# A change to a kernel

A Trainium2 kernel in raw Bass. Each change is traced through the code before it is run; then its result is given, and at the end why.

## The inputs

From the reference program:

~~~python
D_MODEL = 1024
BATCH = 1
SEQ = 512
DEPTH = 2
DEC_BATCH = 1
DEC_SEQ = 64
PAST_LEN = 256
CHUNK = 64
N_A = DEPTH // 2
N_B = DEPTH - N_A
A_HEADS = 16
Q_LORA = 384
KV_LORA = 256
NOPE_DIM = 64
ROPE_DIM = 32
V_DIM = 64
QK_DIM = NOPE_DIM + ROPE_DIM
ROPE_THETA = 10000.0
Q_BLOCK = 128
B_HEADS = 16
B_HEAD_DIM = D_MODEL // B_HEADS
LEFT_CHUNKS = 8
B_WINDOW = LEFT_CHUNKS * CHUNK
REL_CLIP = 128
P_HEADS = 8
N_KEYS = 128
N_EXPERTS = N_KEYS * N_KEYS
P_DKEY = 128
P_HALF = P_DKEY // 2
P_TOPK = 16
PEER_BLOCK = 128
NEG = -1e30
kernel_name = "yoco_mla_band_peer_stream_step"
_drawn_inputs = setup_inputs
def setup_inputs(seed: int = 0) -> dict:
    key = jax.random.key(seed)
    ks = iter(jax.random.split(key, 48))
    def nrm(shape, scale):
        return jax.random.normal(next(ks), shape, jnp.float32) * scale
    def gain(shape):
        return 1.0 + nrm(shape, 0.05)
    D = D_MODEL
    b_cache = min(B_WINDOW, PAST_LEN)
    return {
        "x_prompt": nrm((BATCH, SEQ, D), 1.0),
        "x_sample": nrm((DEC_BATCH, DEC_SEQ, D), 1.0),
        "c_prompt": nrm((BATCH, D), 1.0),
        "c_sample": nrm((DEC_BATCH, D), 1.0),
        "cache_a_ckv": nrm((N_A, DEC_BATCH, PAST_LEN, KV_LORA), 1.0),
        "cache_a_krope": nrm((N_A, DEC_BATCH, PAST_LEN, ROPE_DIM), 1.0),
        "cache_b_k": nrm((DEC_BATCH, b_cache, B_HEADS, B_HEAD_DIM), 1.0),
        "cache_b_v": nrm((DEC_BATCH, b_cache, B_HEADS, B_HEAD_DIM), 1.0),
        "ada_w": nrm((DEPTH, D, 6 * D), 0.5 * D ** -0.5),
        "ada_b": nrm((DEPTH, 6 * D), 0.02),
        "norm_mix_w": gain((DEPTH, D)),
        "norm_ffn_w": gain((DEPTH, D)),
        "a_w_in": nrm((N_A, D, Q_LORA + KV_LORA + ROPE_DIM), D ** -0.5),
        "a_q_lora_norm": gain((N_A, Q_LORA)),
        "a_kv_lora_norm": gain((N_A, KV_LORA)),
        "a_w_uq": nrm((N_A, Q_LORA, A_HEADS * QK_DIM), Q_LORA ** -0.5),
        "a_w_ukv": nrm((N_A, KV_LORA, A_HEADS * (NOPE_DIM + V_DIM)), KV_LORA ** -0.5),
        "a_q_norm": gain((N_A, QK_DIM)),
        "a_k_norm": gain((N_A, QK_DIM)),
        "a_w_o": nrm((N_A, A_HEADS * V_DIM, D), (A_HEADS * V_DIM) ** -0.5),
        "kv_ada_w": nrm((D, 2 * D), 0.5 * D ** -0.5),
        "kv_ada_b": nrm((2 * D,), 0.02),
        "kv_norm_w": gain((D,)),
        "b_w_kv": nrm((D, 2 * B_HEADS * B_HEAD_DIM), D ** -0.5),
        "b_k_norm": gain((B_HEAD_DIM,)),
        "b_w_q": nrm((N_B, D, B_HEADS * B_HEAD_DIM), D ** -0.5),
        "b_q_norm": gain((N_B, B_HEAD_DIM)),
        "b_rel_bias": nrm((N_B, B_HEADS, 2 * REL_CLIP + 1), 0.5),
        "b_w_o": nrm((N_B, B_HEADS * B_HEAD_DIM, D), (B_HEADS * B_HEAD_DIM) ** -0.5),
        "p_w_q": nrm((DEPTH, D, P_HEADS * P_DKEY), D ** -0.5),
        "p_subkeys": nrm((DEPTH, P_HEADS, 2, N_KEYS, P_HALF), P_HALF ** -0.5),
        "p_u": nrm((DEPTH, N_EXPERTS, D), D ** -0.5),
        "p_v": nrm((DEPTH, N_EXPERTS, D), P_HEADS ** -0.5),
    }
def setup_inputs(seed=0):
    import zlib
    import numpy as np
    out = dict(_drawn_inputs(seed))
    spreads = {}
    factors = {'cache_a_krope': 3.75,
     'norm_ffn_w': 2.802,
     'a_q_lora_norm': 8.0,
     'a_q_norm': 8.0,
     'a_k_norm': 8.0,
     'b_q_norm': 8.0,
     'b_rel_bias': 2.943}
    for name, (base, spread) in spreads.items():
        noise = np.random.default_rng([zlib.crc32(name.encode()), seed]).standard_normal(out[name].shape)
        drawn = base * np.exp(spread * noise) if base else spread * noise
        out[name] = __import__('jax').numpy.asarray(drawn.astype(out[name].dtype))
    for name, factor in factors.items():
        out[name] = (out[name] * factor).astype(out[name].dtype)
    return out
~~~

## The kernel

This version passes the check below. Parts that the changes do not touch are left out, as marked.

~~~python
from contextlib import ExitStack
import numpy as np
import concourse.bass as bass
from concourse import mybir
F32 = mybir.dt.float32
U32 = mybir.dt.uint32
ALU = mybir.AluOpType
ACT = mybir.ActivationFunctionType
AX = mybir.AxisListType
D = 1024
C = D // 128
SEQ = 512
DEC = 64
PAST = 256
CHUNK = 64
HEADS = 16
# ... lines 17 to 21 left out
QK = NOPE + ROPE
VD = 64
LAT = Q_LORA + KV_LORA + ROPE
BD = 64
REL = 128
PH = 8
# ... lines 28 to 33 left out
TILES = 5
PT = SEQ // 128
ROWS = [128] * PT + [DEC]
MODS = 14
# ... lines 38 to 46 stand in the diff
STRIDE = 32
# ... lines 48 to 50 left out
FIRST = 4
STRIP = 512
ORDER = [PT] + list(range(PT))
GATES = [0, 1, 1, 1, 1, 2, 3, 3, 3, 3]
# ... lines 55 to 60 left out
def build(nc, a, o):
    ctx = ExitStack()
    with ctx:
        def sb(name, n, parts=128, dt=F32):
            return ctx.enter_context(nc.sbuf_tensor(name, [parts, n], dt))
        sem_names = {}
        def sem(name):
            if name not in sem_names:
                sem_names[name] = ctx.enter_context(nc.semaphore(name))
            return sem_names[name]
        X = sb("X", TILES * D)
        G = sb("G", 2 * D)
        A = sb("A", 43936)
# ... lines 74 to 86 left out
        P = ctx.enter_context(nc.psum_tensor("P", [128, 8, 512], F32))
        xt = [X[:, t * D:(t + 1) * D] for t in range(TILES)]
        G_mix, G_ffn = G[:, 0:D], G[:, D:2 * D]
# ... lines 90 to 107 left out
        xn = A[:, 31520:32544]
# ... lines 109 to 131 left out
        gate = [A[:, 43680 + 128 * b:43808 + 128 * b] for b in range(2)]
# ... lines 133 to 139 stand in the diff
        past_kr = A[:, 30784:30784 + 2 * ROPE].rearrange("p (b n) -> p b n", b=2)
        w_in = matrix(0, LAT, C)
        w_uq = matrix(C * LAT, HEADS * QK, 3)
        w_ukv = matrix(9984, 2 * D, 2)
        lat = A[:, 14368:15040]
        latT = [A[:, at:at + 640].rearrange("p (c n) -> p c n", c=5) for at in (15040, 15680)]
# ... lines 146 to 156 left out
        modTv = modT[:, :].rearrange("p (s j c) -> p s j c", s=2, j=MODS)
        gainv = gain[:, :].rearrange("p (s n c) -> p s n c", s=2, n=5)
        normv = normw[:, :].rearrange("p (n c) -> p n c", n=5)
        SHIFT = {"mix0": 0, "ffn0": 3, "mix1": 6, "ffn1": 9, "kv": 12}
# ... lines 161 to 167 stand in the diff
                norms.append(("mid", ORDER[stage - MIDDLE]))
# ... lines 169 to 198 stand in the diff
        def emptied(kind, i, x):
            if kind == "xn":
                return ("half_modulated", i + 1) if x == 0 else ("hT_ready", norm_at["mix0", ORDER[i]] + 1)
            name, parts = {"keys": ("k_copied", 2), "values": ("v_copied", 2), "lat": ("lat_copied", 2), "latT": ("latents_copied", 2),
# ... lines 203 to 206 left out
        mod_dram = scratch("mod_scratch", 2, MODS, D)
# ... lines 208 to 217 left out
        def mods_of(lo, hi):
            if lo < 1:
# ... lines 220 to 230 stand in the diff
            if not has_middle(stage):
# ... lines 232 to 241 left out
        def row_slot(u, i):
# ... lines 243 to 245 left out
            b, turn = i % (V_SLOTS + U_SLOTS), i // (V_SLOTS + U_SLOTS)
# ... lines 247 to 265 left out
        def pull(side, n=1):
            for _ in range(n):
                next(side, None)
        block = ctx.enter_context(nc.Block())
        @block.sync
        def _(sp):
            def load(dst, src, name, **kw):
# ... lines 273 to 307 stand in the diff
            load(rope[:, :], a["rope"], "const_loaded")
            load(qkw[:, :], a["qkw"].partition_broadcast(128), "const_loaded")
            load(normv, a["norms"].rearrange("n (p c) -> p n c", c=C), "const_loaded")
            load(iota[:, :], a["iota"], "const_loaded")
# ... lines 312 to 328 stand in the diff
                def keys(g):
                    pair = C * u + g
                    if pair >= 2:
                        sp.wait_ge(sem("scores_ready"), 2 * (pair - 1))
# ... lines 333 to 381 left out
                for g in range(C):
                    if g + 2 < C:
                        keys(g + 2)
                    if g + 1 < C:
                        if layer == 1 and g + 2 < C:
# ... lines 387 to 397 stand in the diff
                    if c == 3:
                        sp.wait_ge(sem("out_chunks"), C)
                    elif c >= 4:
                        sp.wait_ge(sem("pq_chunks"), c - 3)
                    load(mid_ring[c % 4], a["p_w_q"][0].rearrange("(p c) n -> p c n", c=C)[:, c, :], f"mid{c % 4}_loaded")
                sp.wait_ge(sem("pq_multiplied"), 2)
            def projections_stored(blocks):
                sp.wait_ge(sem("vA_stored"), 16 * blocks)
# ... lines 406 to 410 left out
            def middle(i):
# ... lines 412 to 427 left out
                sp.wait_ge(sem("bkT_copied"), i + 1)
                load(kB_dram[0][:, :, rows_of(t)].rearrange("g p n -> p g n") if t < PT else kB_dram[1].rearrange("g p n -> p g n"),
                     kTst[:, :, 0:r], "kB_stored")
                sp.wait_ge(sem("bqT_copied"), i + 1)
                load(qB_dram[t, :, :, 0:r].rearrange("g p n -> p g n"), qTst[:, :, 0:r], "qB_stored")
                for name in ("bk_stored", "bv_stored", "vB_stored", "kB_stored", "qB_stored"):
# ... lines 434 to 441 stand in the diff
            load(o["bv_s"][0:PAST - DEC, :], a["past_v"][DEC:PAST, :], "kept_past_stored")
            for u in range(1, UNITS):
                layer, k = place(u)
                if k == 1:
                    sp.wait_ge(sem("mixed"), u)
# ... lines 447 to 479 left out
        def _(pe):
# ... lines 481 to 486 left out
            def turn_norm(kind, t):
                r, b0 = ROWS[t], NORM_BANK[kind]
                pe.wait_ge(sem("xn_ready"), norm_at[kind, t] + 1)
                for c in range(C):
                    ins = pe.transpose(P[:, b0 + c // 4, (c % 4) * 128:(c % 4) * 128 + r], xn[0:r, c:D:C], ident[0:r, 0:r])
                ins.then_inc(sem("xn_turned"), 1)
# ... lines 493 to 503 stand in the diff
                    for c in (2 * h, 2 * h + 1):
# ... lines 505 to 507 left out
                    ins.then_inc(sem("ada_used"), 1)
                    yield
            def block_rows(n):
                kind, k = KEYS_A[n]
                return ROWS[k] if kind == "new" else 128
            def bank(*use):
                for last in before[use]:
                    name, count = emptied(*last)
# ... lines 516 to 519 left out
            def multiply_keys(n, half):
                r = block_rows(n)
                if n < 2:
                    pe.wait_ge(sem("past_lat_loaded"), 32)
# ... lines 524 to 531 stand in the diff
                ins.then_inc(sem("keys_multiplied"), 1)
            def multiply_values(n, half):
                r, b = block_rows(n), bank("values", n, half)
                for c in range(2):
                    ins = pe.matmul(P[0:r, b, :], latents_of(n, c), w_ukv[:, c, D + 512 * half:D + 512 * half + 512], start=(c == 0), stop=(c == 1))
                ins.then_inc(sem("v_multiplied"), 1)
# ... lines 538 to 544 stand in the diff
                ins.then_inc(sem("xn_turned" if half else "half_turned"), 1)
            def multiply_latents(i, x):
                t = ORDER[i]
                r, (lo, hi) = ROWS[t], ((0, Q_LORA), (Q_LORA, LAT))[x]
                pe.wait_ge(sem("hT_ready"), norm_at["mix0", t] + 1)
                pe.wait_ge(sem("w_in_loaded"), 16)
# ... lines 551 to 554 left out
            def turn_latents(i, x):
                r = ROWS[ORDER[i]]
                pe.wait_ge(sem("latents_normed"), i + 1)
                b = bank("latT", i, x)
                for n, c in enumerate(((0, 1, 2), (3, 4))[x]):
                    ins = pe.transpose(P[:, b, n * 128:n * 128 + r], lat[0:r, c * 128:(c + 1) * 128], ident[0:r, 0:r])
                ins.then_inc(sem("latents_turned"), 1)
            def multiply_queries(i, x):
                r = ROWS[ORDER[i]]
                pe.wait_ge(sem("w_uq_loaded"), 16)
                pe.wait_ge(sem("latents_copied"), 2 * i + 2)
                b = bank("q", i, x)
                for c in range(3):
                    ins = pe.matmul(P[0:r, b, 0:384], latT[i % 2][:, c, 0:r], w_uq[:, c, 384 * x:384 * x + 384], start=(c == 0), stop=(c == 2))
                ins.then_inc(sem("q_multiplied"), 1)
# ... lines 570 to 573 left out
            def turn_queries(i):
                pe.wait_ge(sem("q_normed"), i + 1)
                for x in range(4):
                    turn_heads("qT", x, qn_r, ROWS[ORDER[i]], bank("qT", i, x), "q_turned")
            def turn_keys(n):
# ... lines 579 to 585 stand in the diff
                multiply_keys(n, 1)
                yield
                for half in range(2):
# ... lines 589 to 604 stand in the diff
                        multiply_queries(now, x)
                    if x % 2 == 1:
                        yield
                if new:
# ... lines 609 to 634 stand in the diff
                        pe.wait_ge(sem(name), k + 1)
                for i in range(HEADS + 3):
                    n = u * HEADS + i
                    if i < HEADS:
                        pair = n // 2
                        pe.wait_ge(sem(f"keys{pair % 2}_loaded"), keys_loaded(pair))
# ... lines 641 to 774 left out
            def middle(i):
# ... lines 776 to 799 left out
# ... lines 800 to 813 stand in the diff
                    pull(steps.get(x, iter(())))
            pe.wait_ge(sem("qT_copied"), 4 * TILES)
            pe.wait_ge(sem("keysT_copied"), 4 * len(KEYS_A))
# ... lines 817 to 843 left out
        def _(act):
# ... lines 845 to 864 left out
            def block(n):
                kind, k = KEYS_A[n]
                return (0, k) if kind == "new" and k < PT else (1, k if kind == "past" else 2)
            def block_rows(n):
                kind, k = KEYS_A[n]
                return ROWS[k] if kind == "new" else 128
            def copy_raw_keys(n, half):
                r = block_rows(n)
                act.wait_ge(sem("keys_multiplied"), 2 * n + half + 1)
                if n and not half:
                    act.wait_ge(sem("keys_turned"), 4 * n)
                act.copy(kn_r.rearrange("p (h e) -> p h e", h=HEADS)[0:r, 8 * half:8 * half + 8, 0:NOPE],
                         P[0:r, bank_of("keys", n, half), :].rearrange("p (h e) -> p h e", h=8)).then_inc(sem("k_copied"), 1)
            def square_keys(n):
                r = block_rows(n)
# ... lines 880 to 887 stand in the diff
# ... lines 888 to 890 left out
                for half in range(2):
                    act.wait_ge(sem("v_multiplied"), 2 * n + half + 1)
                    act.copy(Vst[0:r, 512 * half:512 * half + 512], P[0:r, bank_of("values", n, half), :]).then_inc(sem("v_copied"), 1)
                act.wait_ge(sem("v_copied"), 2 * n + 2)
                store(vA_dram[s][:, 0:r, b, :].rearrange("g p n -> p g n"), Vst[0:r, :].rearrange("p (g n) -> p g n", g=C), "vA_stored")
            def modulate_rows(i, half):
# ... lines 897 to 907 left out
            def rms_keys(n):
                r = block_rows(n)
                act.wait_ge(sem("keys_squares_summed"), n + 1)
                act.activation(stat[0:r, 48:64], stat[0:r, 32:48], ACT.Sqrt, scale=1.0 / QK, bias=eps[0:r, :]).then_inc(sem("keys_rms"), 1)
            def copy_keys(n):
                r, (s, b) = block_rows(n), block(n)
                for x in range(4):
                    half = x // 2
# ... lines 916 to 923 stand in the diff
                        act.wait_ge(sem("keysT_copied"), 4 * n + x + 1)
# ... lines 925 to 932 stand in the diff
                    act.wait_ge(sem("latents_multiplied"), 2 * i + x + 1)
                    act.copy(lat[0:r, lo:hi], P[0:r, bank_of("lat", i, x), 0:hi - lo]).then_inc(sem("lat_copied"), 1)
            def rms_latents(i):
                r = ROWS[ORDER[i]]
                act.wait_ge(sem("lat_copied"), 2 * i + 2)
                act.activation(T1[0:r, 0:Q_LORA], lat[0:r, 0:Q_LORA], ACT.Square, accum_out=stat[0:r, 2:3])
                step(act.activation(T1[0:r, Q_LORA:Q_LORA + KV_LORA], lat[0:r, Q_LORA:Q_LORA + KV_LORA], ACT.Square, accum_out=stat[0:r, 3:4]))
                act.activation(stat[0:r, 4:5], stat[0:r, 2:3], ACT.Sqrt, scale=1.0 / Q_LORA, bias=eps[0:r, :])
                act.activation(stat[0:r, 5:6], stat[0:r, 3:4], ACT.Sqrt, scale=1.0 / KV_LORA, bias=eps[0:r, :]).then_inc(sem("latents_rms"), 1)
            def copy_latents(i):
# ... lines 943 to 950 left out
            def copy_raw_queries(i, x):
                r = ROWS[ORDER[i]]
                act.wait_ge(sem("q_multiplied"), 4 * i + x + 1)
                if i and x == 0:
                    act.wait_ge(sem("q_turned"), 4 * i)
                act.copy(qn_r[0:r, 384 * x:384 * x + 384], P[0:r, bank_of("q", i, x), 0:384]).then_inc(sem("q_copied"), 1)
# ... lines 957 to 963 stand in the diff
                act.wait_ge(sem("q_squares_summed"), i + 1)
                act.activation(stat[0:r, 80:96], stat[0:r, 64:80], ACT.Sqrt, scale=1.0 / QK, bias=eps[0:r, :]).then_inc(sem("q_rms"), 1)
            def copy_queries(i):
                t = ORDER[i]
                r = ROWS[t]
                for x in range(4):
# ... lines 970 to 976 stand in the diff
                        act.wait_ge(sem("qT_copied"), 4 * i + x + 1)
                        store(qA_dram[t, 8 * half:8 * half + 8, :, 0:r].rearrange("h p n -> p h n"), staged[half][0:QK, :, 0:r], f"qA{half}_stored")
            def project(n):
                now, ahead = n - 2, n - 1
# ... lines 981 to 1015 left out
# ... lines 1016 to 1024 stand in the diff
# ... lines 1025 to 1138 left out
            def project_rest():
                for n in range(EARLY, len(KEYS_A)):
                    yield from project(n)
            def choose_exps(k):
# ... lines 1143 to 1152 stand in the diff
                    pull(steps.get(x, iter(())))
# ... lines 1154 to 1177 left out
        def _(dve):
# ... lines 1179 to 1182 left out
            def divide(kind, t):
                r, i = ROWS[t], norm_at[kind, t]
                dve.wait_ge(sem("rms_ready"), i + 1)
                step(dve.reciprocal(stat[0:r, 6:7], stat[0:r, 1:2]))
                dve.tensor_scalar(xn[0:r, :], xt[t][0:r, :], stat[0:r, 6:7], None, ALU.mult).then_inc(sem("xn_ready"), 1)
# ... lines 1188 to 1211 left out
# ... lines 1212 to 1218 stand in the diff
                dve.wait_ge(sem(name), 16 * 2 * turns)
                for kind in kinds:
                    for s in range(2):
                        ins = dve.scalar_tensor_tensor(gainv[:, s, NORM[kind], :], modTv[:, s, SCALE[kind], :], 1.0, normv[:, NORM[kind], :], ALU.add, ALU.mult)
                return ins
            def sum_key_squares(n):
                kind, k = KEYS_A[n]
# ... lines 1226 to 1234 left out
            def norm_keys(n):
                kind, k = KEYS_A[n]
                r = ROWS[k] if kind == "new" else 128
                kr = lat[0:r, 640:672] if kind == "new" else past_kr[:, n, :]
# ... lines 1239 to 1246 stand in the diff
                step(dve.tensor_tensor(kn[0:r, :, :], kn[0:r, :, :], bc(qkw[0:r, QK:2 * QK].unsqueeze(1), [r, HEADS, QK]), ALU.mult))
                tile = (k if k < PT else 2) if kind == "new" else k
                rotate(kn, r, tile).then_inc(sem("keys_normed"), 1)
            def norm_latents(i):
                r = ROWS[ORDER[i]]
                dve.wait_ge(sem("latents_rms"), i + 1)
                step(dve.reciprocal(stat[0:r, 4:6], stat[0:r, 4:6]))
                dve.scalar_tensor_tensor(lat[0:r, 0:Q_LORA], lat[0:r, 0:Q_LORA], stat[0:r, 4:5], rows_r[0:r, 0:Q_LORA], ALU.mult, ALU.mult)
                dve.scalar_tensor_tensor(lat[0:r, Q_LORA:640], lat[0:r, Q_LORA:640], stat[0:r, 5:6], rows_r[0:r, Q_LORA:640], ALU.mult, ALU.mult)\
                   .then_inc(sem("latents_normed"), 1)
            def sum_query_squares(i):
                r = ROWS[ORDER[i]]
                dve.wait_ge(sem("q_squared"), i + 1)
                dve.tensor_reduce(stat[0:r, 64:80], T1[0:r, 0:HEADS * QK].rearrange("p (h e) -> p h e", h=HEADS), AX.X, ALU.add).then_inc(sem("q_squares_summed"), 1)
            def norm_queries(i):
                t = ORDER[i]
# ... lines 1263 to 1274 stand in the diff
                now, ahead = n - 2, n - 1
# ... lines 1276 to 1283 left out
                        gains(("mix0",), "mods0_loaded").then_inc(sem("mix_gains_ready"), 1)
# ... lines 1285 to 1292 left out
                yield
# ... lines 1294 to 1309 stand in the diff
                for i in range(HEADS + 1):
# ... lines 1311 to 1319 left out
                    if i < HEADS:
# ... lines 1321 to 1326 left out
                        else:
# ... lines 1328 to 1331 left out
                            dve.wait_ge(sem(f"strip{m % 4}_loaded"), 16 * (m // 4 + 1))
                            dve.tensor_tensor_reduce(probs[n % 2][0:r, 0:nk], P[0:r, n % 2, 0:nk], strips[m % 4][0:r, 0:nk], -1.0, -LOWEST,
                                                     ALU.add, ALU.min, peak).then_inc(sem("max_ready"), 1)
                    yield
                for _ in range(3):
                    yield
                dve.wait_ge(sem("out_chunks"), C * (u + 1))
                dve.wait_ge(sem("mix_gate_loaded"), 16 * (GATES[u] + 1))
                step(dve.tensor_tensor(xn[0:r, :].rearrange("p (b n) -> p b n", b=2), P[0:r, 4:6, :],
                                       G_mix[0:r, :].rearrange("p (b n) -> p b n", b=2), ALU.mult))
                dve.tensor_tensor(xt[t][0:r, :], xt[t][0:r, :], xn[0:r, :], ALU.add).then_inc(sem("mixed"), 1)
# ... lines 1343 to 1508 left out
            def middle(i):
# ... lines 1510 to 1523 left out
                yield from head_norm(r, i, "bq", 2, 64, qn_b, rows_r[:, 0:BD])
# ... lines 1525 to 1546 stand in the diff
                    pull(steps.get(x, iter(())))
# ... lines 1548 to 1587 left out
        def _(pool):
# ... lines 1589 to 1596 left out
            def gather_v(layer, k, i):
# ... lines 1598 to 1600 left out
                row, name, _ = row_slot(u, i)
# ... lines 1602 to 1614 left out
# ... lines 1615 to 1620 stand in the diff
                ckv, kr = (o["ckv_p"][128 * t:128 * t + 128, :], o["kr_p"][128 * t:128 * t + 128, :]) if t < PT else (o["ckv_s"], o["kr_s"])
                pool.dma_start(ckv, lat[0:r, Q_LORA:Q_LORA + KV_LORA]).then_inc(sem("lat_stored"), 16)
                pool.dma_start(kr, lat[0:r, 640:672]).then_inc(sem("lat_stored"), 16)
# ... lines 1624 to 1695 left out
~~~

## The check

Each version is built for the chip and then run in the instruction-level simulator with its race detector on. The run must end, and the outputs must be finite and agree with the reference within bounds. A version can fail by a data race, a semaphore race, a deadlock, NaN or inf, wrong values, a read of memory that it has not written, or a refusal by the build. The simulator fills memory that was never written with NaN and refuses most reads of bytes that still belong to an earlier tile. The race detector takes semaphore waits and drains, with what follows from them, as order. Queue order serves between TensorE's matmuls and transposes, except in the row-tile case below; on another engine it does not order a compute instruction's write after an earlier compute instruction's read, whatever the distance. It also counts as data races, when nothing orders them, two engines on one PSUM bank and 32-partition quadrant, reads included; two matmuls from different row tiles of one tiling mode into one bank and quadrant; and two Pool instructions in which different Q7 cores both read or both write the same 16 partitions, the cores being counted from each operand's start partition. A wait on an engine's compute instruction covers its earlier compute instructions. Most reads of SBUF or PSUM bytes last written under another tensor's name are refused, padding included.

## Change 1, to the kernel above

~~~diff
--- before.py
+++ after.py
@@ -38,9 +38,9 @@
 ADA_BLOCK = 512
 ADA_BLOCKS = MODS * D // ADA_BLOCK
 ADA_GROUPS = ADA_BLOCKS // 4
-PIECES = [2, 2, 4]
 EARLY = 3
-RAMP = ["llllllQlll" + "aal" * 7 + "a" * 7, "spsssss", "ccp" * 8 + "e" + "ccp" * 7 + "cp" * 5 + "e" + "cp" * 3,
+RAMP = ["llll" + "AAA" + "BBBB" + "AAAAA" + "BB" + "lBB" + "ClClClClCl" + "ll", "aalal" * 7 + "ll", "ssssLsLsL",
+        "ccp" * 8 + "e" + "ccp" * 6 + "cp" * 7 + "e" + "cp" * 3,
         "bdp" * 9 + "bbd" * 6 + "t" + "rdddrdddrdddrdddrdddr", "kkddh" * 8 + "f" + "kkddh" * 8 + "kkkfddhkkk" + "hhhh"]
 U_SLOTS = 4
 V_SLOTS = 8
@@ -133,7 +133,6 @@
         Y = P[:, 6:8, :]
         placed_row = P[:, 4:6, :].rearrange("p b n -> p (b n)")
         ada_w = [A[:, at:at + 4096].rearrange("p (q n) -> p q n", q=4) for at in (25920, 39712, 35616)]
-        late_w = [ada_w[2], ada_w[1]]
         csT = cs[:, :].rearrange("p (c s) -> p c s", c=C)
         first_mods, early_mods, late_mods = A[:, 30848:30848 + ADA_BLOCK], G[:, 0:2 * ADA_BLOCK], A[:, 33568:33568 + 2 * ADA_BLOCK]
         pastT = A[:, 30272:30784].rearrange("p (c n) -> p c n", c=2)
@@ -161,7 +160,7 @@
         SCALE = {k: v + 1 for k, v in SHIFT.items()}
         GATE = {"mix0": 2, "ffn0": 5, "mix1": 8, "ffn1": 11}
         NORM = {"mix0": 0, "mix1": 1, "ffn0": 2, "ffn1": 3, "kv": 4}
-        norms = [("mix0", t) for t in ORDER[:2]] + [("ffn0", ORDER[0])] + [("mix0", t) for t in ORDER[2:]]
+        norms = [("mix0", ORDER[0]), ("ffn0", ORDER[0])] + [("mix0", t) for t in ORDER[1:]]
         for stage in range(UNITS - 1):
             norms.append((f"ffn{(stage + 1) // TILES}", ORDER[(stage + 1) % TILES]))
             if MIDDLE <= stage < MIDDLE + TILES:
@@ -169,30 +168,33 @@
         norm_at = {x: i for i, x in enumerate(norms)}
         NORM_BANK = {"ffn0": 0, "mid": 0, "ffn1": 0}
         KEYS_A = [("past", 0), ("past", 1), ("new", PT)] + [("new", t) for t in range(PT)]
-        uses = []
-        for n in range(len(KEYS_A)):
+        def parts(kind, i, n):
+            return [(kind, i, x) for x in range(n)]
+        uses = parts("keys", 0, 2) + parts("values", 0, 2) + parts("keys", 1, 2)
+        uses += [("xn", 0, 0), ("values", 1, 0), ("xn", 0, 1), ("values", 1, 1)] + parts("lat", 0, 2) + parts("keysT", 0, 4)
+        uses += parts("latT", 0, 2) + parts("keysT", 1, 4) + parts("q", 0, 4) + parts("keys", 2, 2) + parts("values", 2, 2)
+        uses += parts("qT", 0, 4) + parts("keysT", 2, 4)
+        sample_uses = len(uses)
+        uses += parts("xn", 1, 2) + parts("lat", 1, 2) + parts("latT", 1, 2)
+        for n in range(EARLY, len(KEYS_A)):
             now, ahead = n - 2, n - 1
-            uses += [("keys", n, 0), ("keys", n, 1)]
-            if 0 <= ahead < TILES:
+            uses += parts("keys", n, 2)
+            if ahead < TILES:
                 uses += [("xn", ahead, 0), ("values", n, 0), ("xn", ahead, 1), ("values", n, 1)]
             else:
-                uses += [("values", n, 0), ("values", n, 1)]
+                uses += parts("values", n, 2)
             if now >= 2:
-                uses += [("qT", now - 1, x) for x in range(4)]
-            if 0 <= ahead < TILES:
-                uses += [("lat", ahead, 0), ("lat", ahead, 1)]
-            if now >= 0:
-                uses += [("q", now, x) for x in range(4)]
-            if 0 <= ahead < TILES:
-                uses += [("latT", ahead, 0), ("latT", ahead, 1)]
-            uses += [("keysT", n, x) for x in range(4)]
-            if now == 0:
-                uses += [("qT", 0, x) for x in range(4)]
-        uses += [("qT", TILES - 1, x) for x in range(4)]
+                uses += parts("qT", now - 1, 4)
+            if ahead < TILES:
+                uses += parts("lat", ahead, 2)
+            uses += parts("q", now, 4)
+            if ahead < TILES:
+                uses += parts("latT", ahead, 2)
+            uses += parts("keysT", n, 4)
+        uses += parts("qT", TILES - 1, 4)
         banks, before = {}, {}
         for i, x in enumerate(uses):
-            cycle = (4, 5, 6, 7) if i < uses.index(("qT", 0, 0)) else (4, 5) if x[:2] == ("qT", 0) else (6, 7)
-            banks[x] = cycle[i % len(cycle)]
+            banks[x] = i % 6 if i < sample_uses else 6 + i % 2
             before[x] = [y for y in uses[:i] if banks[y] == banks[x]][-1:]
         def bank_of(*use):
             return banks[use]
@@ -220,11 +222,17 @@
                 return first_mods
             return early_mods[:, ADA_BLOCK * (lo - 1):ADA_BLOCK * (hi - 1)] if lo < EARLY else late_mods[:, ADA_BLOCK * ((lo - EARLY) % 2):ADA_BLOCK * ((hi - EARLY - 1) % 2 + 1)]
         def mods_bank(g):
-            return 3 if g < EARLY else 6 + g % 2
+            return 6 + g % 2
         def piece_slot(p):
-            if p < 4 * EARLY:
-                return ada_w[p % 3], f"ada_w{p % 3}_loaded", 16 * (p // 3 + 1)
-            return late_w[p % 2], f"ada_w{p % 2}_loaded", 16 * (4 * EARLY // 3 + (p - 4 * EARLY) // 2 + 1)
+            slots = [q % 3 if q < 9 else 1 + (q + 1) % 2 for q in range(p + 1)]
+            return ada_w[slots[p]], f"ada_w{slots[p]}_loaded", 16 * slots.count(slots[p])
+        def ada_b(lo, hi, q):
+            return a["ada_b"].rearrange("(g q n) -> q g n", q=4, n=ADA_BLOCK)[q][lo:hi]
+        def mod_rows(lo, hi, q):
+            return mod_dram.rearrange("s j n -> s (j n)").rearrange("s (g q n) -> s q g n", q=4, n=ADA_BLOCK)[:, q, lo:hi, :]
+        def piece_rows(p):
+            g, c = p // 4, 2 * ADA_BLOCK * (p % 4)
+            return a["ada_w"][4 * g:4 * g + 4].rearrange("b p n -> p b n")[:, :, c:c + 2 * ADA_BLOCK]
         def has_middle(stage):
             return MIDDLE <= stage < MIDDLE + TILES
         def pulls(stage, m):
@@ -273,35 +281,22 @@
                 sp.dma_start(dst, src, **kw).then_inc(sem(name), 16)
             def rows_of(t):
                 return slice(t * 128, (t + 1) * 128)
-            ada_b = a["ada_b"].rearrange("(g q n) -> q g n", q=4, n=ADA_BLOCK)
-            mod_rows = mod_dram.rearrange("s j n -> s (j n)").rearrange("s (g q n) -> s q g n", q=4, n=ADA_BLOCK)
             def biases_of_mods(lo, hi, name):
                 for q in range(4):
                     load(mods_of(lo, hi)[32 * q:32 * q + 2, :].rearrange("s (g n) -> s g n", n=ADA_BLOCK),
-                         ada_b[q][lo:hi].partition_broadcast(2), name)
-            def pieces(lo, hi):
-                for p in range(lo, hi):
-                    if 3 <= p < 4 * EARLY:
-                        sp.wait_ge(sem("ada_used"), p - 2)
-                    elif p >= 4 * EARLY:
-                        sp.wait_ge(sem("ada_used"), p - 1)
-                    g, c = p // 4, 2 * ADA_BLOCK * (p % 4)
-                    dst, name, _ = piece_slot(p)
-                    load(dst, a["ada_w"][4 * g:4 * g + 4].rearrange("b p n -> p b n")[:, :, c:c + 2 * ADA_BLOCK], name)
-            def pass_mods(lo, hi, name, turn=1):
+                         ada_b(lo, hi, q).partition_broadcast(2), name)
+            def pass_mods(lo, hi, name):
                 sp.wait_ge(sem("mods_summed"), hi)
                 for q in range(4):
-                    load(mod_rows[:, q, lo:hi, :], mods_of(lo, hi)[32 * q:32 * q + 2, :].rearrange("s (g n) -> s g n", n=ADA_BLOCK), f"{name}_stored")
-                sp.wait_ge(sem(f"{name}_stored"), 16 * 4 * turn)
+                    load(mod_rows(lo, hi, q), mods_of(lo, hi)[32 * q:32 * q + 2, :].rearrange("s (g n) -> s g n", n=ADA_BLOCK), f"{name}_stored")
+                sp.wait_ge(sem(f"{name}_stored"), 16 * 4)
                 for s in range(2):
                     load(modTv[:, s, 2 * lo:2 * hi, :], mod_dram[s, 2 * lo:2 * hi, :].rearrange("j (p c) -> p j c", c=C), f"{name}_loaded")
             load(cT[:, 0:2 * C].rearrange("p (s c) -> p s c", s=2), a["c"].rearrange("s (p c) -> p s c", c=C), "c_loaded")
-            pieces(0, 3)
             sp.wait_ge(sem("cleared"), 4)
             biases_of_mods(0, 1, "biases_loaded")
             load(ident[:, :], a["ident"], "const_loaded")
             load(xt[PT][0:DEC, :], a["xs"], "xs_loaded")
-            pieces(3, 4)
             load(pastT, a["past_ckvT"].rearrange("(c p) n -> p c n", c=2), "past_lat_loaded")
             load(past_kr, a["past_kr"].rearrange("(b p) n -> p b n", b=2), "past_lat_loaded")
             load(w_ukv, a["w_ukv"].rearrange("(c p) n -> p c n", c=2), "w_ukv_loaded")
@@ -312,17 +307,12 @@
             load(masks[:, :], a["masks"], "const_loaded")
             load(rows_r[:, :], a["lora"].partition_broadcast(128), "const_loaded")
             load(w_in, a["w_in"].rearrange("(p c) n -> p c n", c=C), "w_in_loaded")
+            load(w_uq, a["w_uq"].rearrange("(c p) n -> p c n", c=3), "w_uq_loaded")
             pass_mods(0, 1, "mods0")
             biases_of_mods(1, EARLY, "biases_loaded")
-            pieces(4, 6)
-            load(w_uq, a["w_uq"].rearrange("(c p) n -> p c n", c=3), "w_uq_loaded")
+            biases_of_mods(EARLY, EARLY + 2, "biases_loaded")
             for t in range(PT):
                 load(xt[t], a["xp"][rows_of(t), :], "x_loaded")
-            pieces(6, 4 * EARLY)
-            pass_mods(1, EARLY, "mods1")
-            load(G_mix, mod_dram[1, GATE["mix0"], :].partition_broadcast(128), "mix_gate_loaded")
-            biases_of_mods(EARLY, EARLY + 2, "biases_loaded")
-            pieces(4 * EARLY, 4 * EARLY + 11)
             def attention(layer, k):
                 t, u = ORDER[k], unit(layer, k)
                 r, nk, s = ROWS[t], keys_of(t), seq_of(t)
@@ -387,11 +377,6 @@
                             biases(g + 2)
                         values(g + 1)
                     out_rows(g)
-                    if u == 0 and g == 0:
-                        pass_mods(EARLY, EARLY + 2, "mods2")
-                        biases_of_mods(EARLY + 2, ADA_GROUPS, "biases_loaded")
-                    if u == 0 and g < 5:
-                        pieces(4 * EARLY + 11 + g, 4 * EARLY + 12 + g)
             def rows_of_selection():
                 sp.wait_ge(sem("values_summed"), HEADS)
                 for c in range(C):
@@ -434,8 +419,9 @@
                     sp.wait_ge(sem(name), 16 * (i + 1))
                 sp.wait_ge(sem("mid_chunks"), n0 + 3 * C)
             projections_stored(3)
+            sp.wait_ge(sem("ada_used"), 7)
             attention(0, 0)
-            pass_mods(EARLY + 2, ADA_GROUPS, "mods2", 2)
+            sp.wait_ge(sem("ada_used"), 4 * ADA_GROUPS)
             load(skT, a["skT"][0], "skT_loaded")
             rows_of_selection()
             load(o["bk_s"][0:PAST - DEC, :], a["past_k"][DEC:PAST, :], "kept_past_stored")
@@ -493,11 +479,7 @@
             def mod_pieces(lo, hi):
                 for p in range(lo, hi):
                     g, h = p // 4, p % 4
-                    if h == 0 and 0 < g < EARLY:
-                        pe.wait_ge(sem("mods_summed"), g)
-                    elif h == 0 and g == EARLY:
-                        pe.wait_ge(sem("keysT_copied"), 4 * EARLY)
-                    elif h == 0 and g >= EARLY + 2:
+                    if h == 0 and g >= 2:
                         pe.wait_ge(sem("mods_summed"), g - 1)
                     slot, name, count = piece_slot(p)
                     pe.wait_ge(sem(name), count)
@@ -524,8 +506,6 @@
                     pe.wait_ge(sem("w_ukv_loaded"), 16)
                 else:
                     pe.wait_ge(sem("latents_copied"), 2 * (n - 1))
-                    if n == EARLY and half == 0:
-                        pe.wait_ge(sem("mods_summed"), ADA_GROUPS)
                 b = bank("keys", n, half)
                 for c in range(2):
                     ins = pe.matmul(P[0:r, b, :], latents_of(n, c), w_ukv[:, c, 512 * half:512 * half + 512], start=(c == 0), stop=(c == 1))
@@ -538,7 +518,11 @@
             def turn_rows(i, half):
                 t = ORDER[i]
                 r = ROWS[t]
+                if i == 0:
+                    pe.wait_ge(sem("const_loaded"), 16 * 7)
                 pe.wait_ge(sem("xn_ready"), norm_at["mix0", t] + 1)
+                if i == 1 and half == 0:
+                    pe.wait_ge(sem("mods_summed"), ADA_GROUPS)
                 b = bank("xn", i, half)
                 for c in range(4):
                     ins = pe.transpose(P[:, b, c * 128:c * 128 + r], xn[0:r, 4 * half + c:D:C], ident[0:r, 0:r])
@@ -579,7 +563,7 @@
                 pe.wait_ge(sem("keys_normed"), n + 1)
                 for x in range(4):
                     turn_heads("keysT", x, kn_r, block_rows(n), bank("keysT", n, x), "keys_turned")
-            def project(n, pieces, each):
+            def project(n):
                 now, ahead = n - 2, n - 1
                 new = 0 <= ahead < TILES
                 multiply_keys(n, 0)
@@ -589,16 +573,13 @@
                     if new:
                         turn_rows(ahead, half)
                     multiply_values(n, half)
-                pull(pieces, each - each // 2)
                 yield
                 if now >= 2:
                     turn_queries(now - 1)
-                pull(pieces, each // 2)
                 yield
                 if new:
                     multiply_latents(ahead, 0)
                     multiply_latents(ahead, 1)
-                pull(pieces, each - each // 2)
                 yield
                 for x in range(4):
                     if now >= 0:
@@ -609,26 +590,45 @@
                     turn_latents(ahead, 0)
                     turn_latents(ahead, 1)
                 yield
+                if n == 0:
+                    pe.wait_ge(sem("const_loaded"), 16 * 7)
                 turn_keys(n)
-                pull(pieces, each // 2)
                 yield
                 if n == len(KEYS_A) - 1:
                     turn_queries(TILES - 1)
                     yield
+            def project_sample():
+                for x in range(4):
+                    multiply_queries(0, x)
+                yield
+                multiply_keys(2, 0)
+                multiply_keys(2, 1)
+                yield
+                multiply_values(2, 0)
+                multiply_values(2, 1)
+                yield
+                turn_queries(0)
+                yield
+                turn_keys(2)
+                yield
+            def latents_of_first_tile():
+                turn_rows(1, 0)
+                turn_rows(1, 1)
+                yield
+                multiply_latents(1, 0)
+                multiply_latents(1, 1)
+                yield
+                turn_latents(1, 0)
+                turn_latents(1, 1)
+                yield
             pe.wait_ge(sem("c_ready"), 1)
-            pieces = mod_pieces(0, 4 * ADA_GROUPS)
-            pull(pieces, 4)
-            pe.wait_ge(sem("const_loaded"), 16 * 7)
-            for n in range(EARLY):
-                for _ in project(n, pieces, PIECES[n] // 2):
-                    pass
             def attention(layer, k):
                 t, u = ORDER[k], unit(layer, k)
                 r, nk, bl = ROWS[t], keys_of(t), blocks_of(t)
                 if u:
                     pe.wait_ge(sem("scores_copied"), u)
                 else:
-                    pe.wait_ge(sem("mods_summed"), EARLY)
+                    pe.wait_ge(sem("keysT_copied"), 4 * EARLY)
                     pe.wait_ge(sem("qT_copied"), 4)
                 if layer == 1:
                     for name in ("bkT_copied", "bqT_copied", "bv_copied"):
@@ -800,14 +800,12 @@
                 yield
             def project_rest():
                 for n in range(EARLY, len(KEYS_A)):
-                    yield from project(n, iter(()), 0)
-            def queries_of_sample():
-                turn_queries(0)
-                yield
+                    yield from project(n)
             def rows_of_experts():
                 turn_experts(0, 0)
                 yield
-            steps = {"l": pieces, "Q": queries_of_sample(), "a": attention(0, 0), "s": select(0, 0), "p": project_rest(), "b": attention(0, 1),
+            steps = {"l": mod_pieces(0, 4 * ADA_GROUPS), "A": project(0), "B": project(1), "C": project_sample(), "L": latents_of_first_tile(),
+                     "a": attention(0, 0), "s": select(0, 0), "p": project_rest(), "b": attention(0, 1),
                      "t": rows_of_experts(), "r": select(0, 1), "h": attention(0, 2)}
             for part in RAMP:
                 for x in part:
@@ -880,8 +878,8 @@
                 act.wait_ge(sem("k_copied"), 2 * n + 2)
                 if n:
                     act.wait_ge(sem("keys_squares_summed"), n)
-                if n >= 3:
-                    act.wait_ge(sem("q_squares_summed"), n - 2)
+                if n >= 2:
+                    act.wait_ge(sem("q_squares_summed"), max(n - 2, 1))
                 act.activation(T1[0:r, 0:D].rearrange("p (h e) -> p h e", h=HEADS), kn_r.rearrange("p (h e) -> p h e", h=HEADS)[0:r, :, 0:NOPE],
                                ACT.Square).then_inc(sem("keys_squared"), 1)
             def copy_values(n):
@@ -916,8 +914,8 @@
                     act.wait_ge(sem("keys_turned"), 4 * n + x + 1)
                     if x % 2 == 0 and n:
                         act.wait_ge(sem(f"kA{half}_stored"), 16 * n)
-                        if n >= 3:
-                            act.wait_ge(sem(f"qA{half}_stored"), 16 * (n - 2))
+                        if n >= 2:
+                            act.wait_ge(sem(f"qA{half}_stored"), 16 * max(n - 2, 1))
                     act.copy(staged[half][0:QK, 4 * (x % 2):4 * (x % 2) + 4, 0:r],
                              P[0:QK, bank_of("keysT", n, x), :].rearrange("p (h n) -> p h n", h=4)[:, :, 0:r]).then_inc(sem("keysT_copied"), 1)
                     if x % 2 == 1:
@@ -925,8 +923,8 @@
                         store(kA_dram[s][8 * half:8 * half + 8, :, 128 * b:128 * b + r].rearrange("h p n -> p h n"), staged[half][0:QK, :, 0:r], f"kA{half}_stored")
             def copy_raw_latents(i):
                 r = ROWS[ORDER[i]]
-                act.wait_ge(sem("keys_normed"), i + 2)
                 if i:
+                    act.wait_ge(sem("keys_normed"), i + 2)
                     act.wait_ge(sem("lat_stored"), 32 * i)
                     act.wait_ge(sem("latents_turned"), 2 * i)
                 for x, (lo, hi) in enumerate(((0, Q_LORA), (Q_LORA, LAT))):
@@ -957,7 +955,7 @@
             def square_queries(i):
                 r = ROWS[ORDER[i]]
                 act.wait_ge(sem("q_copied"), 4 * i + 4)
-                act.wait_ge(sem("keys_normed"), i + 3)
+                act.wait_ge(sem("keys_normed"), i + 3 if i else 2)
                 act.activation(T1[0:r, 0:HEADS * QK], qn_r[0:r, :], ACT.Square).then_inc(sem("q_squared"), 1)
             def rms_queries(i):
                 r = ROWS[ORDER[i]]
@@ -970,7 +968,7 @@
                     half = x // 2
                     act.wait_ge(sem("q_turned"), 4 * i + x + 1)
                     if x % 2 == 0:
-                        act.wait_ge(sem(f"kA{half}_stored"), 16 * (i + 3))
+                        act.wait_ge(sem(f"kA{half}_stored"), 16 * (i + 3 if i else 2))
                     act.copy(staged[half][0:QK, 4 * (x % 2):4 * (x % 2) + 4, 0:r],
                              P[0:QK, bank_of("qT", i, x), :].rearrange("p (h n) -> p h n", h=4)[:, :, 0:r]).then_inc(sem("qT_copied"), 1)
                     if x % 2 == 1:
@@ -1016,9 +1014,33 @@
                 if n == len(KEYS_A) - 1:
                     copy_queries(TILES - 1)
                     yield
-            for n in range(EARLY):
-                for _ in project(n):
-                    pass
+            def project_sample():
+                for x in range(4):
+                    copy_raw_queries(0, x)
+                square_queries(0)
+                yield
+                rms_queries(0)
+                copy_raw_keys(2, 0)
+                copy_raw_keys(2, 1)
+                square_keys(2)
+                yield
+                copy_values(2)
+                rms_keys(2)
+                yield
+                copy_queries(0)
+                yield
+                copy_keys(2)
+                yield
+            def latents_of_first_tile():
+                squares("mix0", ORDER[1])
+                modulate_rows(1, 0)
+                modulate_rows(1, 1)
+                yield
+                copy_raw_latents(1)
+                rms_latents(1)
+                yield
+                copy_latents(1)
+                yield
             def attention(layer, k):
                 t, u = ORDER[k], unit(layer, k)
                 r, nk, bl = ROWS[t], keys_of(t), blocks_of(t)
@@ -1143,10 +1165,7 @@
                 for group in range(2):
                     choose_exp(0, k, group)
                     yield
-            def queries_of_sample():
-                copy_queries(0)
-                yield
-            steps = {"Q": queries_of_sample(), "a": attention(0, 0), "s": select(0, 0), "p": project_rest(), "e": choose_exps(0), "b": attention(0, 1),
+            steps = {"A": project(0), "B": project(1), "C": project_sample(), "L": latents_of_first_tile(), "a": attention(0, 0), "s": select(0, 0), "p": project_rest(), "e": choose_exps(0), "b": attention(0, 1),
                      "r": select(0, 1), "f": choose_exps(1), "h": attention(0, 2)}
             for part in RAMP:
                 for x in part:
@@ -1212,7 +1231,10 @@
             dve.tensor_tensor(csT[:, :, 0:2], cT[:, 0:2 * C].rearrange("p (s c) -> p c s", s=2),
                               cT[:, 2 * C:4 * C].rearrange("p (s c) -> p c s", s=2), ALU.mult).then_inc(sem("c_ready"), 1)
             def sum_mods(g):
-                dve.wait_ge(sem("biases_loaded"), 16 * 4 * (1 if g < 1 else 2 if g < EARLY else 3 if g < EARLY + 2 else 4))
+                if g < EARLY + 2:
+                    dve.wait_ge(sem("biases_loaded"), 16 * 4 * (1 if g < 1 else 2 if g < EARLY else 3))
+                else:
+                    dve.wait_ge(sem("last_biases_loaded"), 16 * 4)
                 dve.wait_ge(sem("ada_used"), 4 * (g + 1))
                 dve.tensor_tensor(mods_of(g, g + 1), P[:, mods_bank(g), :], mods_of(g, g + 1), ALU.add).then_inc(sem("mods_summed"), 1)
             def gains(kinds, name, turns=1):
@@ -1239,8 +1261,8 @@
                 kn = kn_r.rearrange("p (h e) -> p h e", h=HEADS)
                 dve.wait_ge(sem("keys_rms"), n + 1)
                 step(dve.reciprocal(stat[0:r, 48:64], stat[0:r, 48:64]))
-                if n >= 3:
-                    dve.wait_ge(sem("q_normed"), n - 2)
+                if n >= 2:
+                    dve.wait_ge(sem("q_normed"), max(n - 2, 1))
                 inv = stat[0:r, 48:64].unsqueeze(2)
                 dve.tensor_tensor(kn[0:r, :, 0:NOPE], kn[0:r, :, 0:NOPE], bc(inv, [r, HEADS, NOPE]), ALU.mult)
                 step(dve.tensor_tensor(kn[0:r, :, NOPE:QK], bc(kr.unsqueeze(1), [r, HEADS, ROPE]), bc(inv, [r, HEADS, ROPE]), ALU.mult))
@@ -1263,12 +1285,11 @@
                 r = ROWS[t]
                 dve.wait_ge(sem("q_rms"), i + 1)
                 step(dve.reciprocal(stat[0:r, 80:96], stat[0:r, 80:96]))
-                dve.wait_ge(sem("keys_normed"), i + 3)
+                dve.wait_ge(sem("keys_normed"), i + 3 if i else 2)
                 qn = qn_r.rearrange("p (h e) -> p h e", h=HEADS)
                 step(dve.tensor_tensor(qn[0:r, :, :], qn[0:r, :, :], bc(stat[0:r, 80:96].unsqueeze(2), [r, HEADS, QK]), ALU.mult))
                 step(dve.tensor_tensor(qn[0:r, :, :], qn[0:r, :, :], bc(qkw[0:r, 0:QK].unsqueeze(1), [r, HEADS, QK]), ALU.mult))
                 rotate(qn, r, t if t < PT else 2).then_inc(sem("q_normed"), 1)
-            sum_mods(0)
             dve.wait_ge(sem("const_loaded"), 16 * 7)
             step(dve.tensor_scalar(qkw[:, 0:QK], qkw[:, 0:QK], float(QK) ** -0.5, None, ALU.mult))
             def project(n):
@@ -1294,16 +1315,26 @@
                 if now >= 0:
                     sum_query_squares(now)
                 yield
-                if 1 <= n < EARLY:
-                    sum_mods(n)
                 yield
                 if n == len(KEYS_A) - 1:
                     norm_queries(TILES - 1)
                     yield
-            for n in range(EARLY):
-                for _ in project(n):
-                    pass
-            step(gains(("ffn0",), "mods1_loaded"))
+            def project_sample():
+                sum_query_squares(0)
+                yield
+                norm_queries(0)
+                sum_key_squares(2)
+                yield
+                norm_keys(2)
+                yield
+                yield
+                yield
+            def latents_of_first_tile():
+                divide("mix0", ORDER[1])
+                yield
+                norm_latents(1)
+                yield
+                yield
             def attention(layer, k):
                 t, u = ORDER[k], unit(layer, k)
                 r, nk = ROWS[t], keys_of(t)
@@ -1525,22 +1556,23 @@
             def project_rest():
                 for n in range(EARLY, len(KEYS_A)):
                     yield from project(n)
-            def late_mods_summed():
-                for p in range(4 * EARLY, 4 * ADA_GROUPS):
+            def all_mods_summed():
+                for p in range(4 * ADA_GROUPS):
                     if p % 4 == 3:
                         sum_mods(p // 4)
                     yield
-            def queries_of_sample():
-                norm_queries(0)
-                yield
             def rows_of_experts():
                 list_rows(0, 0)
                 yield
+            def prepare_first():
+                step(gains(("ffn0",), "mods1_loaded"))
+                yield from prepare(0, 0)
             def first_dots():
                 for j in range(COLS[ORDER[0]]):
                     dot(0, 0, j)
                     yield
-            steps = {"l": late_mods_summed(), "Q": queries_of_sample(), "a": attention(0, 0), "s": prepare(0, 0), "p": project_rest(), "c": choose(0, 0),
+            steps = {"l": all_mods_summed(), "A": project(0), "B": project(1), "C": project_sample(), "L": latents_of_first_tile(),
+                     "a": attention(0, 0), "s": prepare_first(), "p": project_rest(), "c": choose(0, 0),
                      "b": attention(0, 1), "t": rows_of_experts(), "r": prepare(0, 1), "d": first_dots(), "k": choose(0, 1), "h": attention(0, 2)}
             for part in RAMP:
                 for x in part:
@@ -1615,6 +1647,37 @@
             pool.memset(first_mods, 0.0).then_inc(sem("cleared"), 1)
             pool.memset(early_mods, 0.0).then_inc(sem("cleared"), 1)
             pool.memset(late_mods, 0.0).then_inc(sem("cleared"), 1)
+            def load(dst, src, name):
+                pool.dma_start(dst, src).then_inc(sem(name), 16)
+            def store_mods(lo, hi, name):
+                pool.wait_ge(sem("mods_summed"), hi)
+                for q in range(4):
+                    load(mod_rows(lo, hi, q), mods_of(lo, hi)[32 * q:32 * q + 2, :].rearrange("s (g n) -> s g n", n=ADA_BLOCK), f"{name}_stored")
+            def load_mods(lo, hi, name, turn=1):
+                pool.wait_ge(sem(f"{name}_stored"), 16 * 4 * turn)
+                for s in range(2):
+                    load(modTv[:, s, 2 * lo:2 * hi, :], mod_dram[s, 2 * lo:2 * hi, :].rearrange("j (p c) -> p j c", c=C), f"{name}_loaded")
+            for p in range(4 * ADA_GROUPS):
+                if p == 4:
+                    pool.wait_ge(sem("w_in_loaded"), 16)
+                if p >= 3:
+                    pool.wait_ge(sem("ada_used"), p - 2 if p < 9 else p - 1)
+                slot, name, _ = piece_slot(p)
+                load(slot, piece_rows(p), name)
+                if p == 13:
+                    store_mods(1, EARLY, "mods1")
+                elif p == 14:
+                    load_mods(1, EARLY, "mods1")
+                    load(G_mix, mod_dram[1, GATE["mix0"], :].partition_broadcast(128), "mix_gate_loaded")
+                elif p == 21:
+                    store_mods(EARLY, EARLY + 2, "mods2")
+                elif p == 22:
+                    load_mods(EARLY, EARLY + 2, "mods2")
+                    for q in range(4):
+                        load(mods_of(EARLY + 2, ADA_GROUPS)[32 * q:32 * q + 2, :].rearrange("s (g n) -> s g n", n=ADA_BLOCK),
+                             ada_b(EARLY + 2, ADA_GROUPS, q).partition_broadcast(2), "last_biases_loaded")
+            store_mods(EARLY + 2, ADA_GROUPS, "mods2")
+            load_mods(EARLY + 2, ADA_GROUPS, "mods2", 2)
             for i, t in enumerate(ORDER):
                 r = ROWS[t]
                 pool.wait_ge(sem("latents_normed"), i + 1)
~~~

### Trace

1. Hunks in order.
   - RAMP: new "l" mod pieces, "A" project(0), "B" project(1), "C" project_sample, "L" latents_of_first_tile. PIECES and late_w go.
   - norms: ffn0 of the sample moves ahead of mix0 of the first prompt tile.
   - uses/banks: sample uses take banks `i % 6`, later ones `6 + i % 2`. mods_bank is 6 + g % 2.
   - ada_b, mod_rows and piece_rows become helpers; piece_slot gets a new body.
   - Sync: piece loads and mods1/mods2 passing leave; w_uq and late biases load earlier; ada_used waits 7 and 28 appear.
   - PE: mod_pieces waits, turn_rows waits, project without pieces, two new generators, the attention wait.
   - ACT: changed waits in square_keys, copy_keys, copy_raw_latents, square_queries and copy_queries; two new generators.
   - DVE: sum_mods waits, norm_keys/norm_queries waits, new generators, prepare_first.
   - Pool: piece loads and mod stores/loads, ahead of the latent stores.

2. RAMP counts. ADA_GROUPS is 14*1024/512/4 = 7, so there are 28 pieces. "l": 4 + 1 + 5 + 2 = 12, then 2*7 + 2 = 16, total 28. PE project(n) has 8 yields: keys; values; turn_queries; latents; q01; q23; latT; keysT. "A" is 3 + 5 = 8, "B" is 4 + 2 + 2 = 8, "C" is 5 and "L" is 3. "p" is 8 + 6 + 7 + 3 + 9 = 33 = 4*8 + 1. "c" is 16 + 12 + 7 + 3 = 38, as before. The counts agree.

3. Piece slots. For p < 9 the slot is p % 3 and the wait is ada_used p-2, so p=3 waits for 1 and p=8 for 6. p=9 takes 1 + 10 % 2 = slot 1, last held by p=7; its wait is 8. p=10 takes slot 2, last held by p=8; its wait is 9. p=27 waits for 26. Slot 0 ends with p=6, and Sync waits for ada_used 7 before attention. Each reload follows the last reader.

4. Mod banks. Group g uses bank 6 + g % 2, and `if h == 0 and g >= 2: pe.wait_ge(sem("mods_summed"), g - 1)` frees it: g=2 waits for 1. The tile-1 transposes into banks 6 and 7 wait for mods_summed 7. Closed.

5. Mod storage. early_mods is G[:, 0:1024], which is G_mix; its gate load follows the mods1_stored wait of 64 in load_mods on Pool. late_mods takes the last biases only after mods2_stored 64. Both reuses are ordered.

6. Uses list, numbered: keys0 at 0,1; values0 at 2,3; keys1 at 4,5; xn(0,0) 6; values(1,0) 7; xn(0,1) 8; values(1,1) 9; lat(0,0) 10; lat(0,1) 11; keysT0 12-15; latT0 16,17; keysT1 18-21. PE issue order: AAA gives keys0 and values0; BBBB gives keys1, rows/values1 and latents of 0; AAAAA gives keysT0; then latT0 and keysT1. The order matches the list. Banks: keys(1,0) is 4 and keys(1,1) is 5; lat(0,0) is 10 % 6 = 4 and lat(0,1) is 5.

7. Who must empty bank 4 before lat(0,0)? `before` holds keys(1,0). `emptied` maps keys to ("k_copied", 2 parts), which for n=1, half=0 means count 3. (The formula's last lines and multiply_latents' bank call are left out; the copy counts elsewhere fix both meanings.) So at step B4 PE waits for k_copied 3.

8. Can ACT deliver k_copied 3? copy_raw_keys(1, 0) holds `if n and not half: act.wait_ge(sem("keys_turned"), 4 * n)`, that is keys_turned 4, because kn_r is one buffer shared by all key blocks. This wait is untouched.

9. Who raises keys_turned to 4? turn_keys(0) gives one increment per x; copy_keys' own wait `4 * n + x + 1` confirms four per block. turn_keys(0) is the last real step of project(0), the eighth "A".
   Could it fall in the first AAA? The three steps are multiply_keys, multiply_values, and the turn_queries slot, which is empty at n=0. No. It falls at the end of AAAAA, after BBBB.

10. The cycle: PE at the fourth "B" waits for k_copied 3. ACT waits for keys_turned 4 before it can write block 1 into kn_r. keys_turned 4 needs PE to finish the eighth "A", behind the fourth "B" on PE's in-order stream. k_copied stays at 2.
   Does ACT's hidden project body offer a way round? Wherever copy_raw_keys(1, 0) stands, it carries the keys_turned wait, and nothing else raises k_copied past 2 for block 1. Block 2's copies stand in project_sample, later, and wait for keys_turned 8. No escape.
   The old order ran project(0) to its end before project(1), so keys_turned 4 was posted before PE asked for block 1's copies.

11. Does PE reach that point? Pieces 0-3 need Pool loads with no ada_used wait up to p=2; p=3 waits for ada_used 1, which PE supplies. keys0 waits for past_lat and w_ukv, loaded by Sync after `cleared` 4, which Pool posts before its loop. xn(0,0) in bank 0 needs keys(0,0) copied, which ACT does with no turn wait at n=0. Whether PE stops at the latents' bank wait or earlier at an hT_ready wait behind the same blocked ACT copy depends on hidden ACT order; either way it stops.

12. Remaining places, briefly. The dropped keys_normed wait in copy_raw_latents(0): keys 0 and 1 read past_kr rather than lat. Whether rotate's scratch is T1 is left out, so a T1 race stays undecided. Pool's latent stores now stand behind all 28 pieces, but "L" starts after mods_summed 7, so they add no cycle. modulate_rows(1) over hT after the ffn0 selection rests on hidden lines.

13. Weighing. The PE/ACT cycle is certain on every schedule, since it comes from program order and two semaphore counts. It falls in the first projection steps, ahead of the undecided points. The forecast is a deadlock between PE's bank wait on k_copied 3 and ACT's wait on keys_turned 4.

Verdict before the run: it deadlocks (chance of passing: 4 in 100).

### Result

The version deadlocked.

~~~text
DeadlockException: Deadlock detected!
simulate(): machine quiescent with 19 timeline(s) still parked — deadlock:
  core 0 I-11417: parked on SemWait { wait: SyncWait { sync_type: semaphore, id: 222, ant_name: Some("keys_squared"), wait_mode: sem_ge_imm, wait_value: Some(2), wait_reg: None }, receive_overhead_ns: 7 }
  core 0 I-1274: parked on SemWait { wait: SyncWait { sync_type: semaphore, id: 173, ant_name: Some("hT_ready"), wait_mode: sem_ge_imm, wait_value: Some(1), wait_reg: None }, receive_overhead_ns: 12 }
  core 0 I-19264: parked on SemWait { wait: SyncWait { sync_type: semaphore, id: 118, ant_name: Some("ada_used"), wait_mode: sem_ge_imm, wait_value: Some(5), wait_reg: None }, receive_overhead_ns: 8 }
[cut]
~~~

## Trying a fix

Step 10 holds: PE's `hT_ready` 1 and DVE's `keys_squared` 2 stand behind ACT's `keys_turned` 4 (cut); Pool's `ada_used` 5 follows. Block 0 must leave `kn_r` first. Also, `biases_loaded` 128 races with batch three, and T1 likely needs two waits.

~~~diff
--- before.py
+++ after.py
@@ -40,5 +40,5 @@
 ADA_GROUPS = ADA_BLOCKS // 4
 EARLY = 3
-RAMP = ["llll" + "AAA" + "BBBB" + "AAAAA" + "BB" + "lBB" + "ClClClClCl" + "ll", "aalal" * 7 + "ll", "ssssLsLsL",
+RAMP = ["llll" + "A" * 8 + "B" * 6 + "lBB" + "ClClClClCl" + "ll", "aalal" * 7 + "ll", "ssssLsLsL",
         "ccp" * 8 + "e" + "ccp" * 6 + "cp" * 7 + "e" + "cp" * 3,
         "bdp" * 9 + "bbd" * 6 + "t" + "rdddrdddrdddrdddrdddr", "kkddh" * 8 + "f" + "kkddh" * 8 + "kkkfddhkkk" + "hhhh"]
@@ -171,6 +171,6 @@
         def parts(kind, i, n):
             return [(kind, i, x) for x in range(n)]
-        uses = parts("keys", 0, 2) + parts("values", 0, 2) + parts("keys", 1, 2)
-        uses += [("xn", 0, 0), ("values", 1, 0), ("xn", 0, 1), ("values", 1, 1)] + parts("lat", 0, 2) + parts("keysT", 0, 4)
+        uses = parts("keys", 0, 2) + parts("values", 0, 2) + parts("keysT", 0, 4) + parts("keys", 1, 2)
+        uses += [("xn", 0, 0), ("values", 1, 0), ("xn", 0, 1), ("values", 1, 1)] + parts("lat", 0, 2)
         uses += parts("latT", 0, 2) + parts("keysT", 1, 4) + parts("q", 0, 4) + parts("keys", 2, 2) + parts("values", 2, 2)
         uses += parts("qT", 0, 4) + parts("keysT", 2, 4)
@@ -881,4 +881,6 @@
                 if n >= 2:
                     act.wait_ge(sem("q_squares_summed"), max(n - 2, 1))
+                if n == 2:
+                    act.wait_ge(sem("q_normed"), 1)
                 act.activation(T1[0:r, 0:D].rearrange("p (h e) -> p h e", h=HEADS), kn_r.rearrange("p (h e) -> p h e", h=HEADS)[0:r, :, 0:NOPE],
                                ACT.Square).then_inc(sem("keys_squared"), 1)
@@ -924,6 +926,6 @@
             def copy_raw_latents(i):
                 r = ROWS[ORDER[i]]
+                act.wait_ge(sem("keys_normed"), i + 2)
                 if i:
-                    act.wait_ge(sem("keys_normed"), i + 2)
                     act.wait_ge(sem("lat_stored"), 32 * i)
                     act.wait_ge(sem("latents_turned"), 2 * i)
@@ -1233,5 +1235,5 @@
             def sum_mods(g):
                 if g < EARLY + 2:
-                    dve.wait_ge(sem("biases_loaded"), 16 * 4 * (1 if g < 1 else 2 if g < EARLY else 3))
+                    dve.wait_ge(sem("biases_loaded"), 16 * 4 * (1 if g < 1 else 3))
                 else:
                     dve.wait_ge(sem("last_biases_loaded"), 16 * 4)
~~~

All eight `A` steps now precede `B`, and `uses` follows that order, still with 38 sample uses, so `keys_turned` 4 arrives. Waiting for all three bias batches closes the count race. `keys_normed` 2 and `q_normed` 1 guard T1 if `rotate` uses it; DVE posts both without needing the held ACT step. The hidden order of `select` against the `L` steps, and buffers under `late_mods`, remain the main risk. Chance of passing: 66 in 100.

The patched version stopped with an error in the simulator.

~~~text
RuntimeError: Attempt to update semaphore #137 mix_gate_loaded but it's being used by a software dma
~~~

### A second try, on top of the first

The first deadlock no longer shows; the run now stops at a fault it hid. The simulator refuses an update of `mix_gate_loaded` because a software DMA uses it. The change moved the first `G_mix` load into Pool's loop, `elif p == 14:`, so Pool's descriptor generator raises that semaphore. The later gate loads, counted by DVE's `16 * (GATES[u] + 1)`, likely come from Sync's left-out lines after `sp.wait_ge(sem("mixed"), u)`, a hardware queue. The other printed Pool DMA semaphores (`ada_w*`, `mods1_*`, `mods2_*`, `last_biases_loaded`, `lat_stored`) have no printed Sync or ACT increment. One repair is one kind of issuer for `mix_gate_loaded` with its counts kept. Returning only this load to Sync, behind all four Pool stores (`mods1_stored` 64), does that.

~~~diff
--- before.py
+++ after.py
@@ -421,4 +421,6 @@
             projections_stored(3)
             sp.wait_ge(sem("ada_used"), 7)
+            sp.wait_ge(sem("mods1_stored"), 16 * 4)
+            load(G_mix, mod_dram[1, GATE["mix0"], :].partition_broadcast(128), "mix_gate_loaded")
             attention(0, 0)
             sp.wait_ge(sem("ada_used"), 4 * ADA_GROUPS)
@@ -1671,5 +1673,4 @@
                 elif p == 14:
                     load_mods(1, EARLY, "mods1")
-                    load(G_mix, mod_dram[1, GATE["mix0"], :].partition_broadcast(128), "mix_gate_loaded")
                 elif p == 21:
                     store_mods(EARLY, EARLY + 2, "mods2")
~~~

`mix_gate_loaded` is again raised outside Pool, with the same totals. The `mods1_stored` wait orders the write of `G` after DVE's sums and Pool's reads. It cannot close a cycle: Pool stores after `ada_used` 12 and `mods_summed` 3, both reached before the first `a`, with Sync's earlier loads already issued. A data race in left-out lines, such as `select` beside the `L` steps or a buffer under `late_mods`, may still show. Chance of passing: 64 in 100.

The patched version passed the check.

The run bears out both repairs: the new order of `RAMP` and `uses` lets the projections finish, and Sync may raise `mix_gate_loaded`. "Step 10 holds" is true of the cycle, but PE is parked on `hT_ready`, not `k_copied`. The T1 waits and Sync's later gate loads were guesses at left-out lines; neither these waits nor the `biases_loaded` hunk was tested alone. The overlap of blocks 0 and 1 is given up; nothing ran on a chip.

## Why change 1 failed

Each engine runs its stream in order, so a wait can never end if its producer depends on work that stands behind the wait in the same stream. At the fourth "B" PE waits for `hT_ready` 1, which stands behind ACT's copy of block 1 and its wait for `keys_turned` 4; PE's own eighth "A", behind the fourth "B", raises that count. The wait for `keys_turned` protects `kn_r` in both versions; running `project(0)` to its end before `project(1)` let that wait be met. A chip would hang too: the Trainium skill, in "Debugging Trainium Hangs", names unsatisfiable semaphore waits as a cause.

The simulator's message gives the second rule: a semaphore in use by Pool's software DMAs may not be raised from outside them. The message does not name the refused updater; that it was one of Sync's gate loads is inferred, and the passing run agrees with it. Before the change Sync issued the first gate load.

The trace in hindsight. Steps 8 and 9 decided it: block 1's copy needs four turns of block 0, which come only from the eighth "A". Step 7, "So at step B4 PE waits for k_copied 3", is false: `multiply_latents` waits for `hT_ready` first. Step 10, "PE at the fourth "B" waits for k_copied 3", and step 13, "PE's bank wait on k_copied 3", repeat it. Step 11 had left room for that wait behind the same ACT copy, so the root cycle stands. That ACT's copy comes before its modulation rests on left-out lines; the parked waits support it.

The trace listed Pool's new loads but did not ask whether a semaphore kept another issuer elsewhere, as `mix_gate_loaded` likely did. It also did not ask whether the third batch on `biases_loaded`, now issued straight after the second, could help fill the wait for 128 in `sum_mods`; nothing ordered its increments after that wait or after the ones it counts. Of step 12's doubts, `modulate_rows(1)` raised no fault in the patched version. The doubt about `rotate` stays open, since that version carries added waits that would guard T1.

To carry over. When steps of two iterations are interleaved, list for each shared buffer the wait that hands it from one iteration to the next, and check that its producer does not stand, in its own engine's stream, behind a wait that needs the work held back by that hand-over. When a DMA moves to another issuer, check who else raises its semaphore.
